# Final-output staging: eight shared slots in place of four, a wider store cadence, and re-keyed store semaphores

A Trainium2 kernel in raw Bass for eight cores, reviewed for correctness before it was run.

## The reference

~~~python
import jax, jax.numpy as jnp
from jax import lax
import numpy as np
D_MODEL = 2048
BATCH = 4
SEQ = 4096
DEPTH = 1
N_BRANCH = 2
BRANCH_WIDTH = 2048
GMLP_WIDTH = BRANCH_WIDTH
GMLP_GROUPS = 8
GMLP_GROUP_DIM = GMLP_WIDTH // GMLP_GROUPS
GMLP_CHUNK = 128
SSD_WIDTH = BRANCH_WIDTH
SSD_HEAD_DIM = 64
SSD_HEADS = SSD_WIDTH // SSD_HEAD_DIM
SSD_GROUPS = 8
SSD_HEADS_PER_GROUP = SSD_HEADS // SSD_GROUPS
SSD_STATE = 128
SSD_CONV = 4
SSD_CHUNK = 128
SSD_CONV_DIM = SSD_WIDTH + 2 * SSD_GROUPS * SSD_STATE
SSD_NORM_GROUP = SSD_WIDTH // SSD_GROUPS
IN_PROJ_DIM = 3 * GMLP_WIDTH + SSD_WIDTH + SSD_CONV_DIM + SSD_HEADS + N_BRANCH * D_MODEL
EPS = 1e-5
kernel_name = "hybrid_gmlp_ssd_gated_merge"
def rms_norm(x, w):
    xf = x.astype(jnp.float32)
    y = xf * lax.rsqrt(jnp.mean(xf * xf, axis=-1, keepdims=True) + EPS)
    return (y * w.astype(jnp.float32)).astype(x.dtype)
def layer_norm(x, w, b):
    xf = x.astype(jnp.float32)
    mu = jnp.mean(xf, axis=-1, keepdims=True)
    var = jnp.mean(jnp.square(xf - mu), axis=-1, keepdims=True)
    y = (xf - mu) * lax.rsqrt(var + EPS)
    return (y * w.astype(jnp.float32) + b.astype(jnp.float32)).astype(x.dtype)
def gmlp_spatial_gating(u, v, z, ln_w, ln_b, w_s, b_s):
    b, s, _ = v.shape
    nc = s // GMLP_CHUNK
    v = layer_norm(v, ln_w, ln_b).reshape(b, nc, GMLP_CHUNK, GMLP_GROUPS, GMLP_GROUP_DIM)
    causal = jnp.tril(jnp.ones((GMLP_CHUNK, GMLP_CHUNK), dtype=bool))
    w_masked = jnp.where(causal[None], w_s, jnp.zeros_like(w_s))
    mixed = jnp.einsum('gts,bcsgd->bctgd', w_masked, v) + b_s.T[None, None, :, :, None]
    return jax.nn.silu(z) * u * mixed.reshape(b, s, GMLP_WIDTH)
def causal_depthwise_conv(u, w, bias):
    k_w = w.shape[0]
    s = u.shape[1]
    up = jnp.pad(u, ((0, 0), (k_w - 1, 0), (0, 0)))
    out = bias
    for k in range(k_w):
        out = out + up[:, k:k + s] * w[k]
    return out
def ssd_chunked_scan(xs, dt, a, bm, cm):
    b, s = xs.shape[:2]
    nc = s // SSD_CHUNK
    L, G, K, P, N = SSD_CHUNK, SSD_GROUPS, SSD_HEADS_PER_GROUP, SSD_HEAD_DIM, SSD_STATE
    x = (xs * dt[..., None]).reshape(b, nc, L, G, K, P)
    adt = (dt * a).reshape(b, nc, L, G, K).astype(jnp.float32)
    bm = bm.reshape(b, nc, L, G, N)
    cm = cm.reshape(b, nc, L, G, N)
    a_cum = jnp.cumsum(adt, axis=2)
    a_cum_t = jnp.moveaxis(a_cum, 2, -1)
    causal = jnp.tril(jnp.ones((L, L), dtype=bool))
    seg = a_cum_t[..., :, None] - a_cum_t[..., None, :]
    decay = jnp.where(causal, jnp.exp(jnp.where(causal, seg, jnp.zeros_like(seg))), jnp.zeros_like(seg))
    cb = jnp.einsum('bclgn,bcsgn->bcgls', cm, bm)
    scores = cb[:, :, :, None] * decay.astype(cb.dtype)
    y_diag = jnp.einsum('bcgkls,bcsgkp->bclgkp', scores, x)
    decay_to_end = jnp.exp(a_cum[:, :, -1:] - a_cum).astype(x.dtype)
    states = jnp.einsum('bclgn,bclgkp->bcgkpn', bm, x * decay_to_end[..., None])
    chunk_decay = jnp.exp(a_cum_t[..., -1]).astype(states.dtype)
    def step(h, inp):
        st, dec = inp
        return h * dec[..., None, None] + st, h
    h0 = jnp.zeros((b, G, K, P, N), dtype=states.dtype)
    _, prev = lax.scan(step, h0, (jnp.moveaxis(states, 1, 0), jnp.moveaxis(chunk_decay, 1, 0)))
    prev = jnp.moveaxis(prev, 0, 1)
    y_off = jnp.einsum('bclgn,bcgkpn->bclgkp', cm, prev) * jnp.exp(a_cum).astype(x.dtype)[..., None]
    return (y_diag + y_off).reshape(b, s, SSD_HEADS, P)
def ssd_branch(z, xbc, dt_raw, conv_w, conv_b, dt_bias, a_log, d_skip, norm_w):
    b, s, _ = xbc.shape
    xbc = jax.nn.silu(causal_depthwise_conv(xbc, conv_w, conv_b))
    gn = SSD_GROUPS * SSD_STATE
    xs = xbc[..., :SSD_WIDTH].reshape(b, s, SSD_HEADS, SSD_HEAD_DIM)
    bm = xbc[..., SSD_WIDTH:SSD_WIDTH + gn].reshape(b, s, SSD_GROUPS, SSD_STATE)
    cm = xbc[..., SSD_WIDTH + gn:].reshape(b, s, SSD_GROUPS, SSD_STATE)
    dt = jax.nn.softplus(dt_raw + dt_bias)
    a = -jnp.exp(a_log)
    y = ssd_chunked_scan(xs, dt, a, bm, cm) + d_skip[:, None] * xs
    y = y.reshape(b, s, SSD_WIDTH) * jax.nn.silu(z)
    yf = y.astype(jnp.float32).reshape(b, s, SSD_GROUPS, SSD_NORM_GROUP)
    yf = yf * lax.rsqrt(jnp.mean(yf * yf, axis=-1, keepdims=True) + EPS)
    return (yf.reshape(b, s, SSD_WIDTH) * norm_w.astype(jnp.float32)).astype(y.dtype)
def setup_inputs(seed: int = 0) -> dict:
    key = jax.random.key(seed)
    ks = jax.random.split(key, 17)
    nrm = jax.random.normal
    x = nrm(ks[0], (BATCH, SEQ, D_MODEL), jnp.float32)
    norm_w = 1.0 + 0.02 * nrm(ks[1], (DEPTH, D_MODEL), jnp.float32)
    w_in = nrm(ks[2], (DEPTH, D_MODEL, IN_PROJ_DIM), jnp.float32) * D_MODEL ** -0.5
    b_gate = 0.02 * nrm(ks[3], (DEPTH, N_BRANCH, D_MODEL), jnp.float32)
    ln_v_w = 1.0 + 0.02 * nrm(ks[4], (DEPTH, GMLP_WIDTH), jnp.float32)
    ln_v_b = 0.02 * nrm(ks[5], (DEPTH, GMLP_WIDTH), jnp.float32)
    w_spatial = nrm(ks[6], (DEPTH, GMLP_GROUPS, GMLP_CHUNK, GMLP_CHUNK), jnp.float32) * GMLP_CHUNK ** -0.5
    b_spatial = 1.0 + 0.1 * nrm(ks[7], (DEPTH, GMLP_GROUPS, GMLP_CHUNK), jnp.float32)
    conv_w = jax.random.uniform(ks[8], (DEPTH, SSD_CONV, SSD_CONV_DIM), jnp.float32, -1.0, 1.0) * SSD_CONV ** -0.5
    conv_b = 0.02 * nrm(ks[9], (DEPTH, SSD_CONV_DIM), jnp.float32)
    dt0 = jnp.exp(jax.random.uniform(ks[10], (DEPTH, SSD_HEADS), jnp.float32, np.log(1e-3), np.log(1e-1)))
    dt_bias = dt0 + jnp.log(-jnp.expm1(-dt0))
    a_log = jnp.log(jax.random.uniform(ks[11], (DEPTH, SSD_HEADS), jnp.float32, 1.0, 16.0))
    d_skip = 1.0 + 0.1 * nrm(ks[12], (DEPTH, SSD_HEADS), jnp.float32)
    ssm_norm_w = 1.0 + 0.02 * nrm(ks[13], (DEPTH, SSD_WIDTH), jnp.float32)
    w_branch = nrm(ks[14], (DEPTH, N_BRANCH, BRANCH_WIDTH, D_MODEL), jnp.float32) * BRANCH_WIDTH ** -0.5
    w_out = nrm(ks[15], (DEPTH, D_MODEL, D_MODEL), jnp.float32) * D_MODEL ** -0.5
    final_norm_w = 1.0 + 0.02 * nrm(ks[16], (D_MODEL,), jnp.float32)
    return {"x": x, "norm_w": norm_w, "w_in": w_in, "b_gate": b_gate, "ln_v_w": ln_v_w, "ln_v_b": ln_v_b,
            "w_spatial": w_spatial, "b_spatial": b_spatial, "conv_w": conv_w, "conv_b": conv_b,
            "dt_bias": dt_bias, "a_log": a_log, "d_skip": d_skip, "ssm_norm_w": ssm_norm_w,
            "w_branch": w_branch, "w_out": w_out, "final_norm_w": final_norm_w}
def reference(x, norm_w, w_in, b_gate, ln_v_w, ln_v_b, w_spatial, b_spatial, conv_w, conv_b,
              dt_bias, a_log, d_skip, ssm_norm_w, w_branch, w_out, final_norm_w):
    b, s, _ = x.shape
    o1 = GMLP_WIDTH
    o2 = 2 * GMLP_WIDTH
    o3 = 3 * GMLP_WIDTH
    o4 = o3 + SSD_WIDTH
    o5 = o4 + SSD_CONV_DIM
    o6 = o5 + SSD_HEADS
    for l in range(DEPTH):
        h = rms_norm(x, norm_w[l])
        proj = h @ w_in[l]
        u, v, z_a = proj[..., :o1], proj[..., o1:o2], proj[..., o2:o3]
        z_b, xbc, dt_raw = proj[..., o3:o4], proj[..., o4:o5], proj[..., o5:o6]
        gate_logits = proj[..., o6:].reshape(b, s, N_BRANCH, D_MODEL)
        y_a = gmlp_spatial_gating(u, v, z_a, ln_v_w[l], ln_v_b[l], w_spatial[l], b_spatial[l])
        y_b = ssd_branch(z_b, xbc, dt_raw, conv_w[l], conv_b[l], dt_bias[l], a_log[l], d_skip[l], ssm_norm_w[l])
        branches = jnp.stack([y_a, y_b], axis=2)
        branch_d = jnp.einsum('bsne,ned->bsnd', branches, w_branch[l])
        gates = jax.nn.sigmoid(gate_logits + b_gate[l])
        merged = jnp.sum(gates * branch_d, axis=2)
        x = x + merged @ w_out[l]
    return rms_norm(x, final_norm_w)
~~~

## The kernel before

This version passed the check below.

Parts that the change does not touch are left out, as marked.

~~~python
import numpy as np
from contextlib import ExitStack
import concourse.bass as bass
import concourse.mybir as mybir
from concourse.bass_utils import run_bass_kernel_spmd
F32 = mybir.dt.float32
BF16 = mybir.dt.bfloat16
AF = mybir.ActivationFunctionType
ALU = mybir.AluOpType
D = 2048
E = 2048
O1, O2, O3, O4 = 2048, 4096, 6144, 8192
OB = O4 + 2048
OC = OB + 1024
O5 = O4 + 4096
O6 = O5 + 32
EPS = 1e-5
NSLOT = 8
NXT = 3
NRS = 8
NCV = 3
NCA = 4
C_NW, C_LNW, C_LNB, C_CW, C_CB, C_SNW, C_BG, C_FW, C_DS, C_FLAG = 0, 16, 32, 48, 176, 208, 224, 256, 272, 288
NCOL = 289
NBLK = 176
def block_of(name, i):
    if name == "z":
        return (i // 2) * 6 + i % 2
    if name == "x":
        return (i // 2) * 6 + 2 + i % 2
    if name == "B":
        return i * 6 + 4
    if name == "C":
        return i * 6 + 5
    if name == "gu":
        return 48 + (i // 2) * 4 + i % 2
    if name == "gz":
        return 48 + (i // 2) * 4 + 2 + i % 2
    if name in ("g0", "g1", "b0", "b1"):
        return 80 + i * 4 + ("g0", "g1", "b0", "b1").index(name)
    if name == "o":
        return 144 + i
    return 160 + i
def is_main(p):
    return p >= 4
def pass_start(p):
    return 24.0 * p if p < 4 else 97.0 + 176.0 * (p - 4)
class Plan:
    def __init__(self):
        self.items = []
    def put(self, beat, *unit):
        self.items.append((beat, len(self.items), unit))
    def order(self):
        return [u for _, _, u in sorted(self.items)]
def conv_block(pl, t, p, n, i, silu):
    pl.put(t, "pj", p, n, i)
    pl.put(t + 1.05, "ev", p, n, i)
    pl.put(t + 1.3, "tp", p, n, i)
    pl.put(silu, "si", p, n, i)
# ... lines 60 to 89 left out
def plan_main(pl, p):
# ... lines 91 to 122 left out
            pl.put(t + 6.4 + 1.2 * q, "tv", p, g, q)
            pl.put(t + 8.3 + 1.6 * q, "st", p, g, q)
            for c in range(2):
                pl.put(t + 8.5 + 1.6 * q + 0.1 * c, "hc", p, g, 2 * q + c)
        pl.put(t + 7.4, "hb", p, g, 0)
        pl.put(t + 8.8, "hb", p, g, 1)
        pl.put(t + 9.0, "hb", p, g, 2)
        pl.put(t + 10.4, "hb", p, g, 3)
        pl.put(t + 7.9, "cb", p, g)
        pl.put(t + 9.0, "cm", p, g)
        pl.put(t + 2.8 if g or p > 4 else t + 6.0, "br", p, g)
        pl.put(t + 7.6, "ee", p, g)
        for hl in range(4):
            pl.put(t + 8.3 + 0.7 * hl, "re", p, g, hl)
        pl.put(t + 11.4, "ex", p, g)
        pl.put(t + 13.2, "yf", p, g)
        pl.put(t + 13.4, "yt", p, g)
        pl.put(t + 13.5, "sm", p, g)
        pl.put(t + 16.2, "yd", p, g)
        pl.put(t + 16.4, "yu", p, g)
        pl.put(t + 18.3, "ys", p, g)
        pl.put(t + 19.7, "yn", p, g)
        pl.put(t + 19.9, "ye", p, g)
        late = t + 22.7 if g < 7 else t + 20.1
        pl.put(late, "yl", p, g)
        pl.put(late + 1.0, "yo", p, g)
    for d in range(16):
        t = b + 96 + 4 * d
        for k, n in enumerate(("g0", "g1", "b0", "b1")):
            pl.put(t + k, "pj", p, n, d)
            pl.put(t + k + 1.05, "ev", p, n, d)
        t = b + 160 + d
        pl.put(t, "pj", p, "o", d)
        pl.put(t + 1.05, "ev", p, "o", d)
        pl.put(t + 2.2, "na", "o", p, d)
    pl.put(b + 177.3, "nf", p)
    pl.put(b + 178.8, "rf", p)
    for d in range(16):
        pl.put(b + 179.5 + 0.3 * d, "fo", p, d)
    if p < 7:
        plan_norm(pl, p + 1, b + 101.0, 2.1, b + 160.6, 0.62)
    if p > 4:
        pl.put(b - 4.6, "da", p)
        pl.put(b - 4.5, "dt", p)
        pl.put(b - 2.7, "db", p)
        pl.put(b - 2.6, "dw", p)
        pl.put(b - 1.3, "dx", p)
        pl.put(b - 1.2, "de", p)
        pl.put(b + 0.9, "ac", p)
        pl.put(b + 1.0, "at", p)
        pl.put(b + 1.1, "as", p)
    else:
        pl.put(b + 0.6, "da", p)
        pl.put(b + 0.8, "dt", p)
        pl.put(b + 2.6, "db", p)
        pl.put(b + 2.8, "dw", p)
        pl.put(b + 4.2, "dx", p)
        pl.put(b + 5.9, "de", p)
        pl.put(b + 0.2, "fh")
        pl.put(b + 5.0, "fH")
        pl.put(b + 4.6, "ac", p)
        pl.put(b + 4.7, "at", p)
        pl.put(b + 4.8, "as", p)
def make_schedule():
    pl = Plan()
    plan_norm(pl, 0, -20.0, 0.5, -9.0, 0.5)
    pl.put(0.1, "su")
    pl.put(8.6, "k0", 0)
    pl.put(8.7, "k0", 1)
    pl.put(10.0, "kc")
    for p in range(4):
        plan_prefix(pl, p)
    for p in range(4, 8):
        plan_main(pl, p)
    for beat, _, u in sorted(pl.items):
        if u[0] == "sc" and u[1] < 4:
            pl.put(beat + 0.3, "xl", u[1] + 1, u[2])
        if u[0] == "sq" and u[1] > 4:
            pl.put(pass_start(u[1] - 1) + 98.2 + 2 * u[2], "xs", u[1], u[2])
        if u[0] == "ev" and u[2] == "o":
            b, d = pass_start(u[1]), u[3]
            pl.put(b + 130.0 + 4 * d if d < NRS else b + 161.5 + d - NRS, "xr", u[1], d)
    return pl.order(), {u: beat for beat, _, u in pl.items}
SCHED, BEAT = make_schedule()
CONVS = [u[1:] for u in SCHED if u[0] == "ev" and u[2] in ("x", "B", "C")]
CONV_AT = {v: i for i, v in enumerate(CONVS)}
WEIGHTS = []
for _u in SCHED:
    if _u[0] == "pj":
        WEIGHTS.append((_u[1], _u[2], _u[3]))
    elif _u[0] == "vv" and _u[3] == 0:
        WEIGHTS += [(_u[1], "v", 4 * _u[2] + q) for q in range(4)]
W_AT = {w: i for i, w in enumerate(WEIGHTS)}
# ... lines 216 to 244 left out
LATE = {"tr": 0.9, "st": 0.7, "vv": 0.4, "mx": 0.4}
def given_back_beat(u):
    return BEAT[released_by(u)] + LATE.get(u[0], 0.0)
def bank_plan():
    held, at, free = {}, {}, {}
    for u in SCHED:
# ... lines 251 to 253 left out
        elif k in ("yf", "yd"):
            banks = [5, 6]
        elif k == "nf" or k == "nx" and u[2] == (0 if u[1] <= 4 else 15):
            banks = [5]
        elif k == "da":
# ... lines 259 to 262 left out
        for b in banks:
            if b in held and bank_given_back(held[b]) not in free[u]:
                free[u].append(bank_given_back(held[b]))
            held[b] = u
    return at, free
BANK, BANK_FREE = bank_plan()
class Signals:
# ... lines 270 to 272 left out
    def sem(self, kind):
        if kind not in self.sems:
            self.sems[kind] = self.es.enter_context(self.nc.semaphore("s_" + kind))
        return self.sems[kind]
    def on(self, kind, *key, by=1):
        n = self.value.get(kind, 0) + by
        self.value[kind] = n
        self.count[(kind,) + key] = n
        return self.sem(kind), by
    def at(self, kind, *key):
        return self.sem(kind), (self.known[(kind,) + key] if self.known else 1)
# ... lines 284 to 288 left out
def _build(known):
    nc = bass.Bass("TRN2", target_bir_lowering=False)
    x_all = nc.dram_tensor("x_all", [8, 128, 8192], F32, kind="ExternalInput").ap()
    wn = nc.dram_tensor("wn", [NBLK, 128, 2048], F32, kind="ExternalInput").ap()
    acd = nc.dram_tensor("acd", [4, 32, 512], F32, kind="Internal").ap()
    wdt_d = nc.dram_tensor("wdt", [128, 512], F32, kind="ExternalInput").ap()
    cols_d = nc.dram_tensor("cols", [128, NCOL], F32, kind="ExternalInput").ap()
    rows_d = nc.dram_tensor("rows", [128, 64], F32, kind="ExternalInput").ap()
    bsb_d = nc.dram_tensor("bsb", [128, 1024], F32, kind="ExternalInput").ap()
    wst_d = nc.dram_tensor("wst", [128, 1024], F32, kind="ExternalInput").ap()
    out_d = nc.dram_tensor("out", [4, 128, 8192], F32, kind="ExternalOutput").ap()
    with ExitStack() as es:
        sg = Signals(nc, es, known)
        on, at = sg.on, sg.at
        def sb(name, shape, dt):
            return es.enter_context(nc.sbuf_tensor("sb_" + name, shape, dt))
# ... lines 305 to 324 left out
        H = sb("H", [128, 8, 256], F32)
        Hbf = sb("Hbf", [128, 2, 4, 256], BF16)
        halo = sb("halo", [128, 32, 3], F32)
        xt = sb("xt", [128, NXT, 512], F32)
        sqp = sb("sqp", [128, 2, 512], BF16)
        xTg = sb("xTg", [128, 2, 2, 512], BF16)
        BTg = sb("BTg", [128, 2, 512], BF16)
        CTg = sb("CTg", [128, 2, 512], BF16)
        szb = sb("szb", [128, 2, 2, 512], BF16)
        xpre = sb("xpre", [128, NCV, 515], F32)
        cacc = sb("cacc", [128, NCA, 512], F32)
        btok = sb("btok", [128, 4, 128], BF16)
        xdt = sb("xdt", [128, 4, 4, 128], BF16)
        xdec = sb("xdec", [128, 4, 256], BF16)
        scT = sb("scT", [128, 4, 512], BF16)
        dec = sb("dec", [128, 4, 512], F32)
        gat = dec[:].rearrange("p (a h) t -> p a h t", h=2)
        e2 = sb("e2", [128, 2, 512], F32)
        yac = sb("yac", [128, 2, 512], F32)
        yrs = sb("yrs", [128, 512], F32)
        acT = sb("acT", [32, 512], F32)
        cbs = sb("cbs", [128, 512], F32)
        gz = sb("gz", [128, 2, 512], F32)
        gmx = sb("gmx", [128, 512], F32)
        xrs = sb("xrs", [128, 512], F32)
        dtt = sb("dtt", [128, 4, 32], F32)
        adt = sb("adt", [128, 4, 32], F32)
        adt_hi = sb("adt_hi", [128, 4, 32], BF16)
        adt_lo = sb("adt_lo", [128, 4, 32], BF16)
        acum = sb("acum", [128, 4, 32], F32)
        aend = sb("aend", [128, 4, 32], F32)
        w2 = sb("w2", [128, 4, 32], F32)
        edec = sb("edec", [128, 4, 32], F32)
        dtmp = sb("dtmp", [128, 4, 32], F32)
        vst = sb("vst", [128, 4, 4, 6], F32)
        mv = sb("mv", [128, 4, 2], F32)
        vrs = sb("vrs", [128, 2, 4], F32)
        ps = es.enter_context(nc.psum_tensor("ps", [128, 4096], F32))
        fout = [e2[:, 0, :], e2[:, 1, :], yac[:, 0, :], yac[:, 1, :]]
        frs = yrs
        def fo_place(p, d):
            return homes[d] if p == 7 else fout[d % 4]
        def fo_by_pool(p, d):
            return p == 7 and d % 3 == 2
        hb0 = Hbf[:, 0, :, :].rearrange("p c n -> p (c n)")
        homes = [cacc[:, i, :] for i in range(NCA)] + [xpre[:, i, 0:512] for i in range(NCV)]
        for pair in (xTg[:, 0], xTg[:, 1], szb[:, 0], szb[:, 1], scT[:, 0:2], scT[:, 2:4], BTg[:], CTg[:]):
            homes.append(pair.rearrange("p j t -> p (j t)").bitcast(F32))
        homes.append(xdec[:].rearrange("p c n -> p (c n)").bitcast(F32))
        residual = [xt[:, i, :] for i in range(NXT)] + [gz[:, 0, :], gz[:, 1, :], gmx[:], cbs[:], e2[:, 1, :]]
        nacc = {"x": e2[:, 0, :], "o": yac[:, 1, :]}
        fsq = [sqp[:, 0, :], sqp[:, 1, :], hb0[:, 0:512], hb0[:, 512:1024]]
        bs_bc = dec[:, 0:2, :].rearrange("p a (g t) -> p (a g) t", g=4)
        ws32 = dec[:, 2:4, :].rearrange("p a (g t) -> p (a g) t", g=4)
        rsW = e2[:].rearrange("p a (g t) -> p (a g) t", g=4)
        def pb(b, lo=0, hi=512):
            return ps[:, b * 512 + lo:b * 512 + hi]
        def trbank(b):
            return pb(b).bitcast(BF16)[:, 0:768].rearrange("p (c n) -> p c n", c=2)
        y2 = ps[:, 5 * 512:7 * 512]
        def hT(p):
            return hT1 if p in (1, 3) else hT0
        def bc(ap, n):
            return ap.unsqueeze(len(ap.shape)).broadcast_to(list(ap.shape) + [n])
        dtb_bc = rows[:, 0:32].unsqueeze(1).broadcast_to([128, 4, 32])
        negA_bc = negA[:].unsqueeze(1).broadcast_to([128, 4, 32])
        def wview(w):
            return ring[:, W_AT[w] % NSLOT, :]
        def xtile(u):
            return homes[u[2]] if u[1] > 4 else xnew[:, u[2], :]
        def back2(p, g):
            return (p, g - 2) if g >= 2 else (p - 1, 6 + g)
        def back1(p, g):
            return (p, g - 1) if g else (p - 1, 7)
        def sync(e):
            for k in range(16):
                e.dma_start(out=xnew[:, k, :], in_=x_all[0][:, k * 512:(k + 1) * 512]).then_inc(*on("xl%d" % k, 0, by=16))
                if k == 3:
                    e.dma_start(out=cols[:], in_=cols_d[:, :]).then_inc(*on("kcols", by=16))
                    e.dma_start(out=rows[:], in_=rows_d[:, :]).then_inc(*on("krows", by=16))
            e.dma_start(out=dec[:, 2:4, :].rearrange("p a t -> p (a t)"), in_=wst_d[:, :]).then_inc(*on("kws", by=16))
            e.dma_start(out=dec[:, 0:2, :].rearrange("p a t -> p (a t)"), in_=bsb_d[:, :]).then_inc(*on("kbs", by=16))
            for u in SCHED:
                if u[0] == "xl":
                    _, p, k = u
                    e.wait_ge(*at("hT", p - 1, k))
                    e.dma_start(out=xnew[:, k, :], in_=x_all[p][:, k * 512:(k + 1) * 512]).then_inc(
                        *on("xl%d" % k, p, by=16))
                elif u[0] == "xs":
                    _, p, k = u
                    if k == 0:
                        e.wait_ge(*at("si", p - 1, "C", 7))
                        e.wait_ge(*at("Hn", p - 1, 7, 3))
                        e.wait_ge(*at("yg", p - 1, 7))
                    if k % 2 == 0:
                        e.wait_ge(*at("pj", p - 1, "g0", k // 2))
                    e.dma_start(out=homes[k], in_=x_all[p][:, k * 512:(k + 1) * 512]).then_inc(*on("xl%d" % k, p, by=16))
                elif u[0] == "xr":
                    _, p, d = u
                    if d == 0:
                        e.wait_ge(*at("ga", p, 15))
                    if d < NRS:
                        e.wait_ge(*at("pj", p, "g0", 8 + d))
                    else:
                        e.wait_ge(*at("xn", p, d - NRS))
                    e.dma_start(out=residual[d % NRS], in_=x_all[p][:, d * 512:(d + 1) * 512]).then_inc(
                        *on("xr%d" % (d % NRS), p, d, by=16))
                elif u[0] == "as":
                    _, p = u
                    e.wait_ge(*at("at0", p))
                    e.dma_start(out=acd[p - 4], in_=acT[:]).then_inc(*on("as", p, by=16))
                elif u[0] == "br":
                    _, p, g = u
                    if g:
                        e.wait_ge(*at("sm", p, g - 1))
                    else:
                        e.wait_ge(*at("as", p))
                        if p > 4:
                            e.wait_ge(*at("mg", p - 1, 15))
                        else:
                            e.wait_ge(*at("Kc", 15))
                    e.dma_start(out=dec[:], in_=acd[p - 4][4 * g:4 * g + 4].unsqueeze(0).broadcast_to([128, 4, 512])).then_inc(
                        *on("br", p, g, by=16))
                elif u[0] == "fo":
                    _, p, d = u
                    e.wait_ge(*at("fp" if fo_by_pool(p, d) else "fo", p, d))
                    e.dma_start(out=out_d[p - 4][:, d * 512:(d + 1) * 512], in_=fo_place(p, d)).then_inc(
                        *on("out%d" % (d % 4), p, d, by=16))
            for d in range(12, 16):
                e.wait_ge(*at("out%d" % (d % 4), 7, d))
        def gpsimd(e):
            def load(i):
                p, name, n = WEIGHTS[i]
                if i >= NSLOT:
                    e.wait_ge(*at(*weight_given_back(WEIGHTS[i - NSLOT])))
                e.dma_start(out=ring[:, i % NSLOT, :], in_=wn[block_of(name, n)]).then_inc(
                    *on("w%d" % (i % NSLOT), WEIGHTS[i], by=16))
            e.memset(ones[:], 1.0).then_inc(*on("const", "ones"))
            for i in range(NSLOT):
                if i < 2:
                    e.wait_ge(*at("xl15" if i else "xl6", 0))
                load(i)
                if i == 2:
                    e.dma_start(out=wdt[:].rearrange("p k c -> p (k c)"), in_=wdt_d[:, :]).then_inc(*on("kwdt", by=16))
            e.memset(halo[:], 0.0).then_inc(*on("const", "halo"))
            e.memset(ident[:], 1.0).then_inc(*on("const", "id0"))
            e.wait_ge(*at("const", "id0"))
            e.affine_select(out=ident[:], in_=ident[:], pattern=[[-1, 128]], compare_op=ALU.is_equal, fill=0.0,
                            base=0, channel_multiplier=1).then_inc(*on("const", "ident"))
            e.memset(tri[:], 1.0).then_inc(*on("const", "tri0"))
            e.wait_ge(*at("const", "tri0"))
            e.affine_select(out=tri[:], in_=tri[:], pattern=[[1, 128]], compare_op=ALU.is_ge, fill=0.0,
                            base=0, channel_multiplier=-1).then_inc(*on("const", "tri"))
            e.memset(mask[:], 1.0).then_inc(*on("const", "mk0"))
            e.wait_ge(*at("const", "mk0"))
            e.affine_select(out=mask[:], in_=mask[:], pattern=[[1, 128]], compare_op=ALU.is_ge, fill=0.0,
                            base=0, channel_multiplier=-1).then_inc(*on("const", "mask"))
            e.memset(H[:], 0.0).then_inc(*on("const", "H"))
            e.memset(xdt[:], 0.0).then_inc(*on("const", "xdt"))
            e.wait_ge(*at("wg0"))
            for g in range(8):
                e.affine_select(out=WgT[:, g, :], in_=WgT[:, g, :], pattern=[[1, 128]], compare_op=ALU.is_ge,
                                fill=0.0, base=0, channel_multiplier=-1).then_inc(*on("const", "WgT", g))
            for i in range(NSLOT, len(WEIGHTS)):
                load(i)
            for d in range(16):
                if fo_by_pool(7, d):
                    if d < 3:
# ... lines 493 to 495 left out
        def tensor(e):
# ... lines 497 to 504 left out
            for u in SCHED:
# ... lines 506 to 520 left out
                elif k == "pj":
# ... lines 522 to 536 left out
                    for kc in range(16):
                        if ready and i == 0:
                            e.wait_ge(*at(*ready[kc]))
                        m = e.matmul(pb(b), lhsT=wv[:, kc, :], rhs=rhs[kc], start=(kc == 0), stop=(kc == 15))
# ... lines 541 to 610 left out
                elif k == "tr":
                    _, p, g, q = u
                    par = g % 2
                    trb = trbank(bank(u))
                    if p == 0 and g == 0:
                        e.wait_ge(*at("const", "ident"))
                    e.wait_ge(*at("si", p, "B", g))
# ... lines 618 to 685 left out
        def scalar(e):
            for u in SCHED:
                k = u[0]
                if k == "sq":
# ... lines 690 to 695 left out
                    elif p:
                        e.wait_ge(*at("nx", p - 1, 14 + kc))
                    dst = nacc["x"] if p > 4 and kc == 0 else sqp[:, kc % 2, :]
                    e.activation(out=dst, in_=xtile(u), func=AF.Square).then_inc(*on("sqp", p, kc))
                elif k == "rs":
# ... lines 701 to 735 left out
                elif k == "k0":
                    _, half = u
                    e.wait_ge(*at("k0", half))
                    e.copy(out=e2[:, half, :], in_=pb(BANK[u])).then_inc(*on("rsw", half))
                elif k == "ev":
                    _, p, n, i = u
# ... lines 742 to 815 left out
                    g = i // 2 if n == "x" else i
                    par = g % 2
                    dst = {"x": xTg[:, par, i % 2, :], "B": BTg[:, par, :], "C": CTg[:, par, :]}[n]
                    e.wait_ge(*at("ct", *v))
                    old = back2(p, g)
                    if old[0] >= 0:
                        e.wait_ge(*at("tr", *old, 1))
                    if old[0] >= 4:
                        if n == "C":
                            e.wait_ge(*at("yf", *old))
                        elif n == "B":
                            e.wait_ge(*at("cb", *old))
                        else:
                            e.wait_ge(*at("yu", *old))
                    e.activation(out=dst, in_=cacc[:, CONV_AT[v] % NCA, :], func=AF.Silu).then_inc(*on("si", *v))
                elif k == "at":
                    _, p = u
                    e.wait_ge(*at("ac", p))
                    if p > 4:
                        e.wait_ge(*at("as", p - 1))
                    b = BANK[("ac", p)] * 512
                    e.copy(out=acT[:], in_=ps[0:32, b:b + 512]).then_inc(*on("at0", p))
                elif k == "hb":
                    _, p, g, c = u
                    if c:
                        e.wait_ge(*at("Hn", p, g, c - 1))
                    else:
                        e.wait_ge(*(at("Hflag") if p == 4 else at("Hn", p - 1, g, 3)))
                        if back2(p, g)[0] >= 4:
                            e.wait_ge(*at("yf", *back2(p, g)))
                        if g == 0 and p > 4:
                            e.wait_ge(*at("nf", p - 1))
                    e.copy(out=Hbf[:, g % 2, c, :], in_=H[:, g, :]).then_inc(*on("hb", p, g, c))
                elif k == "ee":
                    _, p, g = u
                    if g:
                        e.wait_ge(*at("yv", p, g - 1))
                    elif p > 4:
                        e.wait_ge(*at("out0", p - 1, 12))
                        e.wait_ge(*at("out1", p - 1, 13))
                    e.wait_ge(*at("br", p, g))
                    for j in range(2):
                        for r in range(2):
                            m = e.activation(out=e2[64 * r:64 * r + 64, j, :], in_=dec[64 * r:64 * r + 64, 2 * j + r, :], func=AF.Exp)
                    m.then_inc(*on("E2", p, g))
                elif k == "re":
                    _, p, g, hl = u
                    if g == 0 and hl == 0:
                        e.wait_ge(*at("d5", p))
                    if hl == 0:
                        e.wait_ge(*at("E2", p, g))
                    for c in range(4):
                        cs = slice(c * 128, (c + 1) * 128)
                        m = e.activation(out=dec[:, hl, cs], in_=dec[:, hl, cs], func=AF.Relu,
                                         bias=acum[:, c, 4 * g + hl:4 * g + hl + 1], scale=-1.0)
                    m.then_inc(*on("re", p, g, hl))
                elif k == "ex":
                    _, p, g = u
                    e.wait_ge(*at("re", p, g, 3))
                    e.activation(out=dec[:], in_=dec[:], func=AF.Exp, scale=-1.0).then_inc(*on("ex", p, g))
                elif k == "ys":
                    _, p, g = u
                    e.wait_ge(*at("yg", p, g))
                    e.wait_ge(*(at("yn", p, g - 1) if g else at("nx", 4, 15) if p == 4 else at("nf", p - 1)))
                    e.activation(out=sqp[:], in_=yac[:], func=AF.Square).then_inc(*on("ys", p, g))
                elif k == "ye":
                    _, p, g = u
                    e.wait_ge(*at("yn", p, g))
                    if g:
                        e.wait_ge(*at("yo", p, g - 1, 1))
                    elif p > 4:
                        e.wait_ge(*at("fo", p - 1, 15))
                    e.activation(out=yrs[:], in_=pb(BANK[("yn", p, g)]), func=AF.Identity, bias=EPS,
                                 scale=1.0 / 256.0).then_inc(*on("ye", p, g))
                elif k == "yl":
                    _, p, g = u
                    e.wait_ge(*at("ye", p, g))
                    e.activation(out=yrs[:], in_=yrs[:], func=AF.Ln).then_inc(*on("yl0", p, g))
                    e.wait_ge(*at("yl0", p, g))
                    e.activation(out=yrs[:], in_=yrs[:], func=AF.Exp, scale=-0.5).then_inc(*on("yl", p, g))
                elif k == "v1":
                    _, p, j, c = u
                    e.wait_ge(*at("vv", p, j, c))
                    if j == 0 and c == 0:
                        e.wait_ge(*(at("pj", p - 1, "o", 15) if p > 4 else at("pj", 3, "B", 7)))
                    e.copy(out=vn[:, c, j * 512:(j + 1) * 512], in_=pb(BANK[("vv", p, j, c)])).then_inc(*on("v1", p, j, c))
# ... lines 902 to 916 left out
        def vector(e):
            for u in SCHED:
# ... lines 919 to 1045 left out
                elif k == "tv":
# ... lines 1047 to 1060 left out
                    if is_main(p):
                        if old[0] >= 4:
                            e.wait_ge(*at("yd", *old))
                        if p == 4 and g == 0:
                            e.wait_ge(*at("const", "xdt"))
                        for r in range(2):
# ... lines 1067 to 1069 left out
                elif k == "hc":
                    _, p, g, c = u
                    Hg = H[:, g, :].rearrange("p (h n) -> p h n", h=4)
                    if g == 0 and c == 0:
                        e.wait_ge(*at("d9", p))
                        if p == 0:
# ... lines 1076 to 1091 left out
                                    op=ALU.add).then_inc(*on("Hn", p, g, c))
                elif k == "cm":
                    _, p, g = u
                    e.wait_ge(*at("cb", p, g))
                    if p == 4 and g == 0:
                        e.wait_ge(*at("const", "mask"))
                    if g:
                        e.wait_ge(*at("sm", p, g - 1))
                    elif p > 4:
                        e.wait_ge(*at("sm", p - 1, 7))
                    e.tensor_tensor(out=cbs[:].rearrange("p (c t) -> p c t", c=4),
                                    in0=pb(BANK[("cb", p, g)]).rearrange("p (c t) -> p c t", c=4),
                                    in1=mask[:].unsqueeze(1).broadcast_to([128, 4, 128]), op=ALU.mult).then_inc(
                        *on("cm", p, g))
                elif k == "yt":
                    _, p, g = u
                    e.wait_ge(*at("yf", p, g))
                    e.wait_ge(*at("E2", p, g))
                    e2f = e2[:].rearrange("p j t -> p (j t)")
                    e.tensor_tensor(out=e2f, in0=e2f, in1=y2, op=ALU.mult).then_inc(*on("yt", p, g))
                elif k == "sm":
                    _, p, g = u
                    e.wait_ge(*at("ex", p, g))
                    e.wait_ge(*at("cm", p, g))
                    if g:
                        e.wait_ge(*at("yd", p, g - 1))
                    elif p > 4:
                        e.wait_ge(*at("yd", p - 1, 7))
                    e.tensor_tensor(out=scT[:], in0=dec[:], in1=cbs[:].unsqueeze(1).broadcast_to([128, 4, 512]),
                                    op=ALU.mult).then_inc(*on("sm", p, g))
                elif k == "yu":
                    _, p, g = u
                    par = g % 2
                    yf, ef = yac[:].rearrange("p j t -> p (j t)"), e2[:].rearrange("p j t -> p (j t)")
                    e.wait_ge(*at("yd", p, g))
                    if g:
                        e.wait_ge(*at("yo", p, g - 1, 1))
                    elif p > 4:
                        e.wait_ge(*at("out2", p - 1, 14))
                        e.wait_ge(*at("out3", p - 1, 15))
                    for j in range(2):
                        blk = 2 * g + j
                        e.scalar_tensor_tensor(out=yac[:, j, :], in0=xTg[:, par, j, :],
                                               scalar=cols[:, C_DS + blk:C_DS + blk + 1], in1=pb(5 + j),
                                               op0=ALU.mult, op1=ALU.add).then_inc(*on("yu" if j else "yu0", p, g))
                    e.wait_ge(*at("yu", p, g))
                    e.wait_ge(*at("yt", p, g))
                    e.tensor_tensor(out=yf, in0=yf, in1=ef, op=ALU.add).then_inc(*on("yv", p, g))
                    e.wait_ge(*at("yv", p, g))
                    e.wait_ge(*at("sz", p, 2 * g + 1))
                    e.tensor_tensor(out=yf, in0=yf, in1=szb[:, par, :, :].rearrange("p j t -> p (j t)"),
                                    op=ALU.mult).then_inc(*on("yg", p, g))
                elif k == "yo":
                    _, p, g = u
                    e.wait_ge(*at("yl", p, g))
                    if g == 0:
                        e.wait_ge(*(at("fo", p - 1, 15) if p > 4 else at("hT", 4, 15)))
                    for j in range(2):
                        blk = 2 * g + j
                        e.scalar_tensor_tensor(out=yT[:, 16 + blk, :], in0=yac[:, j, :],
                                               scalar=cols[:, C_SNW + blk:C_SNW + blk + 1], in1=yrs[:],
                                               op0=ALU.mult, op1=ALU.mult).then_inc(*on("yo", p, g, j))
                elif k == "v1":
                    _, p, j, c = u
                    e.wait_ge(*at("v1", p, j, c))
                    if j == 0 and c == 0 and p > 4:
                        e.wait_ge(*at("n1", p - 1))
                    e.bn_stats(out=vst[:, c, j, :], in_=pb(BANK[("vv", p, j, c)])).then_inc(*on("bn", p, j, c))
                elif k == "nv":
                    _, p = u
                    e.wait_ge(*at("bn", p, 3, 3))
                    if p > 4:
                        e.wait_ge(*at("vn", p - 1, 3))
                    for c in range(4):
                        e.bn_aggr(out=mv[:, c, :], in_=vst[:, c, :, :].rearrange("p j s -> p (j s)")).then_inc(
                            *on("n1" if c == 3 else "n1_", p))
                    e.wait_ge(*at("n3", p))
                    e.wait_ge(*at("n1", p))
                    e.scalar_tensor_tensor(out=vrs[:, 1, :], in0=mv[:, :, 0], scalar=-1.0, in1=vrs[:, 0, :],
                                           op0=ALU.mult, op1=ALU.mult).then_inc(*on("n4", p))
                    e.wait_ge(*at("n4", p))
                    e.wait_ge(*at("v1", p, 3, 3))
                    for c in range(4):
                        e.tensor_scalar(out=vn[:, c, :], in0=vn[:, c, :], scalar1=vrs[:, 0, c:c + 1],
                                        scalar2=vrs[:, 1, c:c + 1], op0=ALU.mult, op1=ALU.add).then_inc(*on("vn", p, c))
                elif k == "mk":
                    _, p, cb = u
                    b = BANK[("mx", p, cb)]
                    e.wait_ge(*at("mx", p, cb))
                    if cb == 0:
                        e.wait_ge(*(at("Kc", 15) if p == 4 else at("fo", p - 1, 15)))
                    if cb or p > 4:
                        e.wait_ge(*at("ga", *((p, cb - 1) if cb else (p - 1, 15))))
                    else:
                        e.wait_ge(*at("hT", 4, 15))
                    e.scalar_tensor_tensor(out=gmx[:].rearrange("p (c t) -> p c t", c=4),
                                           in0=pb(b).rearrange("p (c t) -> p c t", c=4),
                                           scalar=cols[:, C_LNW + cb:C_LNW + cb + 1],
                                           in1=Kc[:, cb, :].unsqueeze(1).broadcast_to([128, 4, 128]),
                                           op0=ALU.mult, op1=ALU.add).then_inc(*on("mk", p, cb))
                    e.wait_ge(*at("mk", p, cb))
                    e.wait_ge(*at("gm", p, cb))
                    e.tensor_tensor(out=yT[:, cb, :], in0=gz[:, cb % 2, :], in1=gmx[:], op=ALU.mult).then_inc(*on("ga", p, cb))
                elif k == "fo" and not fo_by_pool(*u[1:]):
                    _, p, d = u
                    if d == 0:
                        e.wait_ge(*at("rf", p))
                        e.wait_ge(*at("xn", p, 15))
                    if d >= 4 and p < 7:
                        e.wait_ge(*at("out%d" % (d % 4), p, d - 4))
                    e.scalar_tensor_tensor(out=fo_place(p, d), in0=xnew[:, d, :], scalar=cols[:, C_FW + d:C_FW + d + 1],
                                           in1=frs[:], op0=ALU.mult, op1=ALU.mult).then_inc(*on("fo", p, d))
        with nc.Block() as block:
            block.tensor(tensor)
            block.scalar(scalar)
            block.vector(vector)
            block.gpsimd(gpsimd)
            block.sync(sync)
    return nc, sg.count
def _blk(W, c0, n=128):
    w = W[:, c0:c0 + n].reshape(16, 128, n).transpose(1, 0, 2)
    return np.ascontiguousarray(w).reshape(128, 16 * n)
def _col(v):
    v = np.asarray(v, np.float32)
    return v.reshape(-1, 128).T
def prep_shared(inp):
    w_in = np.asarray(inp["w_in"][0], np.float32)
    w_br = np.asarray(inp["w_branch"][0], np.float32)
    w_out = np.asarray(inp["w_out"][0], np.float32)
    wn = np.empty((NBLK, 128, 2048), np.float32)
    for i in range(16):
        wn[block_of("z", i)] = _blk(w_in, O3 + i * 128)
        wn[block_of("x", i)] = _blk(w_in, O4 + i * 128)
        wn[block_of("gu", i)] = _blk(w_in, i * 128)
        wn[block_of("gz", i)] = _blk(w_in, O2 + i * 128)
        wn[block_of("g0", i)] = _blk(w_in, O6 + i * 128)
        wn[block_of("g1", i)] = _blk(w_in, O6 + 2048 + i * 128)
        wn[block_of("b0", i)] = _blk(w_br[0], i * 128)
        wn[block_of("b1", i)] = _blk(w_br[1], i * 128)
        wn[block_of("o", i)] = _blk(w_out, i * 128)
    for g in range(8):
        wn[block_of("B", g)] = _blk(w_in, OB + g * 128)
        wn[block_of("C", g)] = _blk(w_in, OC + g * 128)
    for j in range(4):
        wn[block_of("v", 4 * j):block_of("v", 4 * j) + 4] = _blk(w_in, O1 + j * 512, 512).reshape(128, 4, 2048).transpose(1, 0, 2)
    wdt = _blk(w_in, O5, 32)
    cols = np.zeros((128, NCOL), np.float32)
    cols[:, C_NW:C_NW + 16] = _col(inp["norm_w"][0])
# ... lines 1240 to 1262 left out
_NC_CACHE = {}
# ... lines 1264 to 1288 left out
~~~

## The change

The final scaled output of passes 4 to 6 was staged through four buffers, so every vector multiply from the fifth on had to wait for an earlier store. The change adds `xt` and `gmx`, which are idle at that time, to give eight slots. The table `FO` uses the two `e2` slots only once, so that the next pass can take `e2` early. Each slot gets its own `out` semaphore, the next owner of each buffer waits for that slot's last store, and the `fo` units are spread at 0.6 beat so that they interleave with the next pass.

~~~diff
--- before.py
+++ after.py
@@ -17,8 +17,10 @@
 EPS = 1e-5
 NSLOT = 8
 NXT = 3
 NRS = 8
+FO = (0, 1, 2, 3, 4, 5, 6, 7, 2, 3, 4, 5, 6, 7, 2, 3)
+FO_BEFORE = {d: max(c for c in range(d) if FO[c] == FO[d]) for d in range(8, 16)}
 NCV = 3
 NCA = 4
 C_NW, C_LNW, C_LNB, C_CW, C_CB, C_SNW, C_BG, C_FW, C_DS, C_FLAG = 0, 16, 32, 48, 176, 208, 224, 256, 272, 288
 NCOL = 289
@@ -157,9 +159,9 @@
         pl.put(t + 2.2, "na", "o", p, d)
     pl.put(b + 177.3, "nf", p)
     pl.put(b + 178.8, "rf", p)
     for d in range(16):
-        pl.put(b + 179.5 + 0.3 * d, "fo", p, d)
+        pl.put(b + 179.4 + 0.6 * d, "fo", p, d)
     if p < 7:
         plan_norm(pl, p + 1, b + 101.0, 2.1, b + 160.6, 0.62)
     if p > 4:
         pl.put(b - 4.6, "da", p)
@@ -359,12 +361,12 @@
         vst = sb("vst", [128, 4, 4, 6], F32)
         mv = sb("mv", [128, 4, 2], F32)
         vrs = sb("vrs", [128, 2, 4], F32)
         ps = es.enter_context(nc.psum_tensor("ps", [128, 4096], F32))
-        fout = [e2[:, 0, :], e2[:, 1, :], yac[:, 0, :], yac[:, 1, :]]
+        fout = [e2[:, 0, :], e2[:, 1, :], xt[:, 0, :], xt[:, 1, :], xt[:, 2, :], gmx[:], yac[:, 0, :], yac[:, 1, :]]
         frs = yrs
         def fo_place(p, d):
-            return homes[d] if p == 7 else fout[d % 4]
+            return homes[d] if p == 7 else fout[FO[d]]
         def fo_by_pool(p, d):
             return p == 7 and d % 3 == 2
         hb0 = Hbf[:, 0, :, :].rearrange("p c n -> p (c n)")
         homes = [cacc[:, i, :] for i in range(NCA)] + [xpre[:, i, 0:512] for i in range(NCV)]
@@ -422,8 +424,12 @@
                 elif u[0] == "xr":
                     _, p, d = u
                     if d == 0:
                         e.wait_ge(*at("ga", p, 15))
+                        if p > 4:
+                            e.wait_ge(*at("out2", p - 1, 14))
+                            e.wait_ge(*at("out3", p - 1, 15))
+                            e.wait_ge(*at("out4", p - 1, 10))
                     if d < NRS:
                         e.wait_ge(*at("pj", p, "g0", 8 + d))
                     else:
                         e.wait_ge(*at("xn", p, d - NRS))
@@ -448,11 +454,11 @@
                 elif u[0] == "fo":
                     _, p, d = u
                     e.wait_ge(*at("fp" if fo_by_pool(p, d) else "fo", p, d))
                     e.dma_start(out=out_d[p - 4][:, d * 512:(d + 1) * 512], in_=fo_place(p, d)).then_inc(
-                        *on("out%d" % (d % 4), p, d, by=16))
-            for d in range(12, 16):
-                e.wait_ge(*at("out%d" % (d % 4), 7, d))
+                        *on("out%d" % FO[d], p, d, by=16))
+            for d in range(16):
+                e.wait_ge(*at("out%d" % FO[d], 7, d))
         def gpsimd(e):
             def load(i):
                 p, name, n = WEIGHTS[i]
                 if i >= NSLOT:
@@ -850,10 +856,10 @@
                     _, p, g = u
                     if g:
                         e.wait_ge(*at("yv", p, g - 1))
                     elif p > 4:
-                        e.wait_ge(*at("out0", p - 1, 12))
-                        e.wait_ge(*at("out1", p - 1, 13))
+                        e.wait_ge(*at("out0", p - 1, 0))
+                        e.wait_ge(*at("out1", p - 1, 1))
                     e.wait_ge(*at("br", p, g))
                     for j in range(2):
                         for r in range(2):
                             m = e.activation(out=e2[64 * r:64 * r + 64, j, :], in_=dec[64 * r:64 * r + 64, 2 * j + r, :], func=AF.Exp)
@@ -1126,10 +1132,10 @@
                     e.wait_ge(*at("yd", p, g))
                     if g:
                         e.wait_ge(*at("yo", p, g - 1, 1))
                     elif p > 4:
-                        e.wait_ge(*at("out2", p - 1, 14))
-                        e.wait_ge(*at("out3", p - 1, 15))
+                        e.wait_ge(*at("out6", p - 1, 12))
+                        e.wait_ge(*at("out7", p - 1, 13))
                     for j in range(2):
                         blk = 2 * g + j
                         e.scalar_tensor_tensor(out=yac[:, j, :], in0=xTg[:, par, j, :],
                                                scalar=cols[:, C_DS + blk:C_DS + blk + 1], in1=pb(5 + j),
@@ -1179,8 +1185,10 @@
                     b = BANK[("mx", p, cb)]
                     e.wait_ge(*at("mx", p, cb))
                     if cb == 0:
                         e.wait_ge(*(at("Kc", 15) if p == 4 else at("fo", p - 1, 15)))
+                    if cb == 0 and p > 4:
+                        e.wait_ge(*at("out5", p - 1, 11))
                     if cb or p > 4:
                         e.wait_ge(*at("ga", *((p, cb - 1) if cb else (p - 1, 15))))
                     else:
                         e.wait_ge(*at("hT", 4, 15))
@@ -1196,10 +1204,10 @@
                     _, p, d = u
                     if d == 0:
                         e.wait_ge(*at("rf", p))
                         e.wait_ge(*at("xn", p, 15))
-                    if d >= 4 and p < 7:
-                        e.wait_ge(*at("out%d" % (d % 4), p, d - 4))
+                    if d >= 8 and p < 7:
+                        e.wait_ge(*at("out%d" % FO[d], p, FO_BEFORE[d]))
                     e.scalar_tensor_tensor(out=fo_place(p, d), in0=xnew[:, d, :], scalar=cols[:, C_FW + d:C_FW + d + 1],
                                            in1=frs[:], op0=ALU.mult, op1=ALU.mult).then_inc(*on("fo", p, d))
         with nc.Block() as block:
             block.tensor(tensor)
~~~

## The check

The check is the build for the chip, then a run in the instruction-level simulator with its race detector on. The run must end, and the outputs must be finite and agree with the reference within bounds. The ways it can end:

A. it passes
B. a data race: two accesses to the same memory (SBUF, PSUM or DRAM) that nothing orders, a PSUM bank conflict among them
C. a semaphore race: a wait that different increments can meet, or an increment or clear that is not ordered with a wait and can change what the wait sees
D. deadlock or hang: instructions wait on each other for ever, whether the build finds the cycle, the simulator stops, or the run times out
E. NaN or inf turns up in an output or on the way
F. wrong values: finite, but they differ from the reference by more than the check allows
G. a read of memory that was never written or still holds another tile's data, or an access out of bounds
H. the build refuses the kernel: no space, an operand or instruction that the hardware rules do not allow, or a check of the builder such as low-precision accumulation
I. the chip stops the program with an error

## The review, before the run

**Slot table.** `FO` sends d=0..7 to slots 0..7, d=8..13 to slots 2..7, and d=14, 15 to slots 2, 3. `FO_BEFORE` gives 8→2, 9→3, 10→4, 11→5, 12→6, 13→7, 14→8, 15→9. The last stores are slot 0: d=0, 1: 1, 2: 14, 3: 15, 4: 10, 5: 11, 6: 12, 7: 13. Every key named in a new wait exists.

**Reuse within a pass (p<7).** `if d >= 8 and p < 7` waits for the previous store of the same slot before the vector engine overwrites it. This is safe, and it leaves one store in flight per semaphore.

**Next owners.**
- `e2`: `ee` waits for `out0` d=0 and `out1` d=1. Safe.
- `yac`: `yu` waits for `out6` d=12 and `out7` d=13. Safe.
- `gmx`: `mk` with cb=0 waits for `out5` d=11. The later residual load into `gmx` follows through `ga`. Safe.
- `xt`: `xr` with d=0 waits for `out2` 14, `out3` 15 and `out4` 10 before any residual load of the pass. Safe if `xt` has no other user in the omitted code. The visible code uses it only through `residual`.

**Previous owners.** Residual reads of `xt`, `gmx` and `e2[:,1]` end at `xn` 15, and `nacc["o"]` in `yac[:,1]` is read before `rf`. `fo` d=0 waits for both.

**Order and deadlock.** The last `fo` falls at b+188.4, which is 12.4 beats into the next pass. `ye` (t+19.9) and `yo` come later. `mk` cb=0 needs all sixteen v blocks, so it comes later too. The visible beats suggest a group period of about 10 to 11, which puts the `br` of group 1 at 12.8 or later, behind the last store. `ee` at t+7.6 needs only d=0 and 1, at 3.4 and 4.0 beats. No cycle found.

**Semaphores across passes.** Each slot's last store in pass p is waited for before that slot's first store in pass p+1: by `ee`, `yu`, `mk`, or the sync queue at `xr`. Ordered.

**Pass 7 and the closing waits.** This place deserves the least trust. In pass 7 the outputs go to sixteen separate `homes`, and `p < 7` switches the store waits off. Nothing therefore orders the stores of one semaphore against each other. `out2` receives d=2, 8 and 14; `out3` receives 3, 9 and 15; `out4` to `out7` receive two each.

The old ending waited only for d=12..15, the final count of each semaphore, which needs every increment. The new ending is `for d in range(16): e.wait_ge(*at("out%d" % FO[d], 7, d))`, and it also waits for intermediate counts.

Let `out2` stand at V after pass 6. The wait for d=2 asks for V+16 when the stores of d=2, 8 and 14 have all been issued and may all be in flight. The +16 of d=8 or d=14, or a mixture of partial increments, can meet it. The same holds for the waits on d=3 to 9.

The Trainium skill's page "DMA: Bandwidth & Descriptors" says that DMA completion is not FIFO per issuing engine, and that two transfers in flight on one semaphore make an intermediate count ambiguous. Elsewhere the visible code keeps one transfer in flight per semaphore wherever an intermediate count is waited for (`w%d`, `xl%d`, `xr%d`).

The data would still be right, because the later waits reach the final counts. A detector that asks which increments can meet a wait should nevertheless object. Waiting only for d=0, 1 and 10..15 would avoid it. The remaining doubt is whether the detector treats stores on one queue as ordered.

**Numerics and shapes.** All slots are [128, 512] F32 and the arithmetic is unchanged. Four more semaphores should fit.

A 0.28, B 0.08, C 0.56, D 0.04, E 0.005, F 0.01, G 0.01, H 0.01, I 0.005

Forecast: C.

## The result

The version failed with a semaphore race.

~~~text
SemaphoreRace: SP (I-33684) waits for semaphore $242 s_out2 >= 160, which can be met by SP (I-33655) (incremented it to 160) and also by SP (I-33679) (incremented it to 192): on hardware the wait may pass after either.
~~~

## The repair

A later version passed the same check. Against the failing version:

~~~diff
--- before.py
+++ after.py
@@ -450,19 +450,19 @@
                         else:
                             e.wait_ge(*at("Kc", 15))
                     e.dma_start(out=dec[:], in_=acd[p - 4][4 * g:4 * g + 4].unsqueeze(0).broadcast_to([128, 4, 512])).then_inc(
                         *on("br", p, g, by=16))
                 elif u[0] == "fo":
                     _, p, d = u
                     e.wait_ge(*at("fp" if fo_by_pool(p, d) else "fo", p, d))
                     e.dma_start(out=out_d[p - 4][:, d * 512:(d + 1) * 512], in_=fo_place(p, d)).then_inc(
                         *on("out%d" % FO[d], p, d, by=16))
-            for d in range(16):
+            for d in (0, 1, 10, 11, 12, 13, 14, 15):
                 e.wait_ge(*at("out%d" % FO[d], 7, d))
         def gpsimd(e):
             def load(i):
                 p, name, n = WEIGHTS[i]
                 if i >= NSLOT:
                     e.wait_ge(*at(*weight_given_back(WEIGHTS[i - NSLOT])))
                 e.dma_start(out=ring[:, i % NSLOT, :], in_=wn[block_of(name, n)]).then_inc(
                     *on("w%d" % (i % NSLOT), WEIGHTS[i], by=16))
             e.memset(ones[:], 1.0).then_inc(*on("const", "ones"))
~~~

## Why

**The lines.** The fault is in the closing loop; under the old keys `range(16)` would have asked for intermediate counts too. The stores now count on `*on("out%d" % FO[d], p, d, by=16)`, and the ending waits for every one of them:

`for d in range(16):`
`    e.wait_ge(*at("out%d" % FO[d], 7, d))`

`FO` sends d=2, 8 and 14 to slot 2, so `s_out2` gains 3 × 16 = 48 per pass.

**The arithmetic.** Passes 4, 5 and 6 bring `s_out2` to 144. In pass 7, d=2 takes it to 160, d=8 to 176 and d=14 to 192. The closing wait for d=2 therefore asks for 160. No other wait in the printed code asks for that value: the vector engine's reuse waits stop at pass 6, and the `xr` waits ask for 48, 96 and 144.

**Why 160 is ambiguous.** In passes 4 to 6 the guard `if d >= 8 and p < 7` puts a wait between two stores of one slot. In pass 7 it is off, rightly, because each output has its own place in `homes`. Nothing then orders the stores of d=2, 8 and 14 against one another. All sixteen stores have been issued before the closing loop begins, so +16 from a later store can stand in for the +16 of d=2.

**The instruction numbers agree.** Each `fo` on the sync queue emits one wait and one store, so d=2 to d=14 spans 12 × 2 = 24 numbers: I-33655 to I-33679. After that come the wait and store of d=15, then the closing waits for d=0 and d=1. The closing wait for d=2 is the fifth instruction after I-33679, which is I-33684. This assumes consecutive numbering within the sync program. The waits for d=0 and d=1 drew no report: slots 0 and 1 take one store per pass, so those are final counts.

**The repair.** The only changed line is `for d in (0, 1, 10, 11, 12, 13, 14, 15):`. It keeps exactly one wait per semaphore, on the last store of each slot. In the ending, `s_out2` is now awaited only at 192, which is the sum of every increment it ever receives and cannot be reached while a store is outstanding. The eight waits dropped (d=2 to 9) are exactly those that asked for an intermediate count.

This is a cure and not a way of silencing the check. The remaining waits still cover all sixteen stores, and no ambiguous wait is left in the ending. The version before the change had the same shape: four unguarded stores per semaphore in pass 7, awaited only at the last. It passed.

**What had nothing to do with it.** The repair leaves alone the slot buffers `xt` and `gmx`, the new waits in `xr`, `ee`, `yu` and `mk`, `FO_BEFORE`, and the 0.6-beat cadence. The repaired version passed with all of them.

**What is not settled.** The tool names d=14 and not d=8 as the other store, and does not say why. It stops at one wait, so reports for the other seven intermediate waits are inferred from the same arithmetic, not run.

## On a chip

The early wait could pass too soon on a chip: the Trainium skill's page "DMA: Bandwidth & Descriptors" says that transfers in flight on one semaphore can fill each other's counts and that completion is not FIFO per issuing engine. No harm to the output follows from the code, because nothing but further waits comes after it and the same loop later waits for the final count of every semaphore. By this reasoning only the checker objects.

## The review in hindsight

The review forecast C and named the line, the semaphore and the mechanism. The deciding step was to compare the old ending with the new one: the old waited "only for d=12..15, the final count of each semaphore", while the new "also waits for intermediate counts". It joined that to the `p < 7` guard, which leaves the pass 7 stores of one slot unordered. Its fix, "Waiting only for d=0, 1 and 10..15", is the repair.

It left V as a symbol. Three passes of three stores give V = 144, hence the 160 that the tool prints.

Its open doubt was whether the detector treats stores on one queue as ordered. The message settles that: both incrementers and the waiter are on SP, and the race is still reported.

## What to carry to other kernels

When a change re-keys DMA semaphores, list for each one the increments in order and every value that is waited for. An intermediate value at which a transfer's count ends, waited for before the full sum, is unambiguous if something keeps the next transfer on that semaphore from being issued until the earlier ones have completed. Where several unordered transfers share a semaphore, check that each wait after them asks for the full sum; in a closing drain that is one wait per semaphore, at its last count. Look hardest at passes where a guard such as `p < 7` removes the reuse waits that kept one transfer in flight.
